# A change to a kernel

A Trainium2 kernel in Tile for eight cores. Each change is traced through the code before it is run; then its result is given, and at the end why.

## The inputs

From the reference program:

~~~python
D_MODEL = 1024
BATCH = 1
SEQ = 512
DEPTH = 1
GRID_W = 64
N_META = 16
NA_HEADS = 8
NA_HEAD_DIM = 64
NA_WIN_ROWS = 8
NA_WIN_COLS = 16
DIFF_HEADS = 4
DIFF_HEAD_DIM = 64
NA_WIDTH = NA_HEADS * NA_HEAD_DIM
DIFF_WIDTH = DIFF_HEADS * 2 * DIFF_HEAD_DIM
N_BRANCH = 2
IN_SPLITS = (NA_WIDTH, NA_WIDTH, NA_WIDTH, DIFF_WIDTH, DIFF_WIDTH, DIFF_WIDTH, D_MODEL, D_MODEL)
IN_COLS = sum(IN_SPLITS)
D_FF = -(-(8 * D_MODEL) // (3 * 256)) * 256
Q_BLOCK = 128
ROPE_THETA = 10000.0
NORM_EPS = 1e-6
SUBLN_EPS = 1e-5
kernel_name = "hybrid_natten_diffattn_gated_block"
_drawn_inputs = setup_float32
def setup_float32(seed: int = 0) -> dict:
    key = jax.random.key(0)
    ks = jax.random.split(key, 20)
    f32 = jnp.float32
    def nrm(k, shape, scale):
        return jax.random.normal(k, shape, f32) * scale
    return {
        "x": nrm(ks[0], (BATCH, SEQ, D_MODEL), 1.0),
        "meta_tokens": nrm(ks[1], (N_META, D_MODEL), 1.0),
        "mix_norm": 1.0 + nrm(ks[2], (DEPTH, D_MODEL), 0.02),
        "w_in": nrm(ks[3], (DEPTH, D_MODEL, IN_COLS), D_MODEL ** -0.5),
        "na_rpb": nrm(ks[4], (DEPTH, NA_HEADS, 2 * NA_WIN_ROWS - 1, 2 * NA_WIN_COLS - 1), 0.1),
        "lambda_q1": nrm(ks[5], (DEPTH, DIFF_HEAD_DIM), 0.1),
        "lambda_k1": nrm(ks[6], (DEPTH, DIFF_HEAD_DIM), 0.1),
        "lambda_q2": nrm(ks[7], (DEPTH, DIFF_HEAD_DIM), 0.1),
        "lambda_k2": nrm(ks[8], (DEPTH, DIFF_HEAD_DIM), 0.1),
        "diff_subln": 1.0 + nrm(ks[9], (DEPTH, 2 * DIFF_HEAD_DIM), 0.02),
        "w_na_out": nrm(ks[10], (DEPTH, NA_WIDTH, D_MODEL), NA_WIDTH ** -0.5),
        "w_diff_out": nrm(ks[11], (DEPTH, DIFF_WIDTH, D_MODEL), DIFF_WIDTH ** -0.5),
        "w_o": nrm(ks[12], (DEPTH, D_MODEL, D_MODEL), D_MODEL ** -0.5),
        "ffn_norm": 1.0 + nrm(ks[13], (DEPTH, D_MODEL), 0.02),
        "w_gate": nrm(ks[14], (DEPTH, D_MODEL, D_FF), D_MODEL ** -0.5),
        "w_up": nrm(ks[15], (DEPTH, D_MODEL, D_FF), D_MODEL ** -0.5),
        "w_down": nrm(ks[16], (DEPTH, D_FF, D_MODEL), D_FF ** -0.5),
        "final_norm": 1.0 + nrm(ks[17], (D_MODEL,), 0.02),
    }
def setup_float32(seed=0):
    import zlib
    import numpy as np
    out = dict(_drawn_inputs(seed))
    spreads = {}
    factors = {'mix_norm': 3.299,
     'na_rpb': 8.0,
     'lambda_q1': 8.0,
     'lambda_k2': 3.286,
     'diff_subln': 5.661,
     'ffn_norm': 3.968,
     'final_norm': 2.868}
    for name, (base, spread) in spreads.items():
        noise = np.random.default_rng([zlib.crc32(name.encode()), seed]).standard_normal(out[name].shape)
        drawn = base * np.exp(spread * noise) if base else spread * noise
        out[name] = __import__('jax').numpy.asarray(drawn.astype(out[name].dtype))
    for name, factor in factors.items():
        out[name] = (out[name] * factor).astype(out[name].dtype)
    return out
def setup_inputs():
    return {k: jnp.asarray(v).astype(jnp.bfloat16) for k, v in setup_float32(0).items()}
~~~

## The kernel

This version passes the check below.

~~~python
import numpy as np
import ml_dtypes
import concourse.bass as bass
from concourse import mybir
BF = mybir.dt.bfloat16
FH = mybir.dt.float16
F32 = mybir.dt.float32
OP = mybir.AluOpType
AF = mybir.ActivationFunctionType
AX = mybir.AxisListType
COMPUTE = {mybir.EngineType.PE, mybir.EngineType.Activation, mybir.EngineType.DVE, mybir.EngineType.Pool, mybir.EngineType.SP}
GROUPS = [list(range(8))]
ALL = ("core_a", "core_b", "hbm")
PARTS = [(0, 16), (16, 32), (48, 16)]
BAND = [0, 1, 3, 4]
ORDER = """
pk0:P pmk:P pmn:P c16m:D pk1:P kNm:D pe0:P bias0:G bias2:D c16:D pcol:P bias1:D pe1:P rc:A uvk:D pdk:P kN:D qN:D pq:P kD:A sn1:P c16q:D uvq:D sn2:P
mn1:D pdq:P mn2:D en1:A v0:P qD:D en2:A nn1:D sd01:P cv0:A nn2:D sd11:P md01:D sn0:P tn2:P md11:D ed01:A v2:P mn0:D ed11:A cn2:D sd10:P cv2:D v3:P
en0:A md10:D nn0:D sd00:P ed10:A sn3:P cv3:D md00:D vm:P v1:P nd1:D cvm:A ed00:A mn3:D vo:P cv1:A nd0:D en3:A td1:P cvo:A nn3:D td0:P cd1:A tn3:P
cd0:A pgs:P tn0:P cn3:D tn1:P gall:A cn0:D po:P cn1:D pon:P osq:A od:A pss:P g1a:P maN0:D rs:D maN1:A pow:G g0a:P dg2:D prb:P g0b:P maD:D ra:G g1b:P
gt0:D th0:A napD:D napG:G tpx:P gt1:D pdf:P rg0:G xT:A th1:A pn0:P rg1:G pn1:P m20:D m10:D mm0:D pxa:P m21:D m11:D mm1:D pxb:P
"""
KIND = [0, 1, 1, 2]
def input_shard_spec():
    return {
        "na_rpb": (None, ALL, None, None),
        "w_gate": (None, None, ALL),
        "w_up": (None, None, ALL),
        "w_down": (None, ALL, None),
    }
def _consts():
    half = 32
    inv = 10000.0 ** (-np.arange(half, dtype=np.float64) / half)
    grid = 16 + np.arange(512).reshape(8, 8, 8).transpose(1, 0, 2).reshape(512)
    pos = np.concatenate([grid, np.arange(16)])
    ang = pos[None, :] * inv[:, None]
    c = np.concatenate([np.cos(ang)] * 4, 0)
    s = np.concatenate([np.sin(ang), -np.sin(ang)] * 2, 0)
    kk = np.stack([c, s], 1)
    g = 0.125 * kk[:, :, 0:512].reshape(128, 2, 64, 2, 4)
    ropeq = np.stack([g[:, :, :, e].reshape(128, 512) for e in range(2)], 0).reshape(256, 512)
    eye = np.eye(128)
    perm = np.zeros((128, 128))
    perm[np.arange(128), np.arange(128) ^ 32] = 1.0
    tabh = np.concatenate([eye, perm], 1).astype(np.float16)
    ropek = kk.reshape(128, 1056).astype(np.float16)
    p = 127 - np.arange(128)
    qq = 8 * (p // 64) + p % 8
    m = np.zeros((128, 2, 3, 32))
    for y, (j, b) in enumerate([(0, 0), (1, 8), (3, 32)]):
        qc = 16 * j + qq
        cs = np.clip(qc - 8, 0, 48)
        kc = b + np.arange(32)
        ok = (kc[None, :] >= cs[:, None]) & (kc[None, :] < cs[:, None] + 16)
        m[:, 0, y] = ok
        m[:, 1, y] = np.where(ok, 0.0, -1e30)
    tabb = np.concatenate([eye, eye[::-1], m.reshape(128, 192), np.tile(np.eye(32), (4, 4)), np.tile(np.eye(16), (8, 4))], 1).astype(ml_dtypes.bfloat16)
    return tabh, ropek, ropeq.astype(np.float16), tabb
def kernel(tc, ins, outs):
    nc = tc.nc
    pid = nc.sync.partition_id()
    par = pid % 2
    tabh_np, ropek_np, ropeq_np, tabb_np = _consts()
    tabh_d = nc.inline_tensor(tabh_np, name="tabh")
    ropek_d = nc.inline_tensor(ropek_np, name="ropek")
    ropeq_d = nc.inline_tensor(ropeq_np, name="ropeq")
    tabb_d = nc.inline_tensor(tabb_np, name="tabb")
    x = ins["x"][0]
    w_in = ins["w_in"][0].rearrange("(k p) c -> p k c", p=128)
    def kp(ap):
        return ap.rearrange("(k p) c -> p k c", p=128)
    with tc.sbuf_pool(name="main", bufs=1) as P, tc.tile_pool(name="scr", bufs=1, space=bass.MemoryType.DRAM) as D:
        hg = [P.tile([128, 4, 8, 64], FH, name=f"hg{h}") for h in range(2)]
        rb = P.tile([128, 8, 64], FH, name="rb")
        rg = [P.tile([128, 8, 64], FH, name=f"rg{i}") for i in range(2)]
        ra = P.tile([128, 8, 64], FH, name="ra")
        xh = [P.tile([128, 8, 8, T], FH, name=f"xh{p}") for p, (o, T) in enumerate(PARTS)]
        r2 = P.tile([128, 8, 64], FH, name="r2")
        yr = [P.tile([128, 8, 8, T], BF, name=f"yr{p}") for p, (o, T) in enumerate(PARTS)]
        oa = [P.tile([4 * T, 8, 256], BF, name=f"oa{p}") for p, (o, T) in enumerate(PARTS)]
        tabb = P.tile([128, 640], BF, name="tabb_s")
        xl = P.tile([64, 1024], BF, name="xl")
        xl2 = P.tile([64, 1024], BF, name="xl2")
        xm = P.tile([16, 1024], BF, name="xm")
        gv = P.tile([17, 128], BF, name="gv")
        z = P.tile([16, 64], BF, name="z")
        zd = D.tile([16, 64], BF, name="zd")
        tabh = P.tile([128, 256], FH, name="tabh_s")
        ropek = P.tile([128, 2, 528], FH, name="ropek_s")
        ropeq = P.tile([128, 2, 256], FH, name="ropeq_s")
        wn = P.tile([128, 8, 128], BF, name="wn")
        wk = P.tile([128, 8, 128], BF, name="wk")
        wq = P.tile([128, 8, 128], BF, name="wq")
        wv = P.tile([128, 8, 192], BF, name="wv")
        wga = P.tile([128, 8, 256], BF, name="wga")
        bz = P.tile([128, 8, 64], BF, name="bz")
        lamv = P.tile([128, 4, 64], BF, name="lamv")
        wna = P.tile([128, 4, 1024], BF, name="wna")
        wdf = P.tile([128, 4, 1024], BF, name="wdf")
        wo = P.tile([128, 8, 1024], BF, name="wo")
        wg = P.tile([128, 8, 352], BF, name="wg")
        wu = P.tile([128, 8, 352], BF, name="wu")
        wd = P.tile([128, 3, 1024], BF, name="wd")
        hd = (pid // 2) * 128
        xr = x.rearrange("(r c) d -> r c d", r=8)
        nc.gpsimd.memset(z[:], 0.0)
        dum = P.tile([128, 1], F32, name="dum")
        nc.vector.memset(dum[:], 0.0)
        nc.scalar.activation(dum[:], dum[:], AF.Exp)
        nc.sync.dma_start(out=xl[:], in_=xr[:, bass.ds(pid * 8, 8), :])
        nc.scalar.dma_start(out=tabb[:], in_=tabb_d[:, :])
        nc.scalar.dma_start(out=gv[0:8], in_=ins["mix_norm"][0].rearrange("(k p) -> k p", p=128))
        nc.scalar.dma_start(out=xm[:], in_=ins["meta_tokens"][:, :])
        nc.scalar.dma_start(out=tabh[:], in_=tabh_d[:, :])
        nc.gpsimd.dma_start(out=z[0:15, 16:47], in_=ins["na_rpb"][0, 0])
        for i, n in enumerate(["lambda_q1", "lambda_q2", "lambda_k1", "lambda_k2"]):
            nc.gpsimd.dma_start(out=lamv[:, i, :], in_=ins[n][0:1, :].to_broadcast([128, 64]))
        nc.sync.dma_start(out=wn[:, :, 0:64], in_=w_in[:, :, bass.ds(pid * 64, 64)])
        nc.sync.dma_start(out=wn[:, :, 64:128], in_=w_in[:, :, bass.ds(pid * 64 + 512, 64)])
        nc.sync.dma_start(out=zd[:], in_=z[:])
        nc.sync.dma_start(out=wk[:], in_=w_in[:, :, bass.ds(hd + 2048, 128)])
        zap = zd[:]
        for a in range(2):
            src = bass.AP(tensor=zap.tensor, offset=zap.offset + 8 * a, ap=[[64, 8], [1, 8], [1, 512]])
            nc.sync.dma_start(out=bz[64 * a:64 * a + 64].rearrange("p a b -> p (a b)"), in_=src)
        grow = {T: P.tile([4 * T, 256], BF, name=f"grow{T}") for T in (16, 32)}
        def late_loads():
            nc.sync.dma_start(out=ropek[:].rearrange("p a t -> p (a t)"), in_=ropek_d[:, :])
            nc.sync.dma_start(out=wq[:], in_=w_in[:, :, bass.ds(hd + 1536, 128)])
            nc.sync.dma_start(out=ropeq[:].rearrange("p a t -> p (a t)"), in_=ropeq_d[bass.ds(par * 128, 128), :])
            nc.sync.dma_start(out=wv[:, :, 64:192], in_=w_in[:, :, bass.ds(hd + 2560, 128)])
            nc.sync.dma_start(out=wv[:, :, 0:64], in_=w_in[:, :, bass.ds(pid * 64 + 1024, 64)])
            nc.sync.dma_start(out=gv[16:17], in_=ins["diff_subln"][0:1, :])
            nc.sync.dma_start(out=gv[8:16], in_=ins["ffn_norm"][0].rearrange("(k p) -> k p", p=128))
            nc.sync.dma_start(out=wga[:], in_=w_in[:, :, bass.ds(pid * 256 + 3072, 256)])
            nc.sync.dma_start(out=xl2[:], in_=x[bass.ds(pid * 64, 64), :])
            nc.sync.dma_start(out=wdf[:], in_=kp(ins["w_diff_out"][0]))
            nc.sync.dma_start(out=wna[:], in_=kp(ins["w_na_out"][0]))
            nc.sync.dma_start(out=wo[:, 0:8:2], in_=kp(ins["w_o"][0])[:, 0:8:2])
            nc.sync.dma_start(out=wo[:, 1:8:2], in_=kp(ins["w_o"][0])[:, 1:8:2])
        def loads_after_gate1():
            nc.sync.dma_start(out=wg[:], in_=kp(ins["w_gate"][0]))
            nc.sync.dma_start(out=wu[:], in_=kp(ins["w_up"][0]))
        def loads_after_merge():
            nc.sync.dma_start(out=wd[:, 0:2], in_=kp(ins["w_down"][0][0:256]))
            nc.sync.dma_start(out=wd[0:96, 2], in_=ins["w_down"][0][256:352])
            for T in (16, 32):
                for q in range(4):
                    nc.sync.dma_start(out=grow[T][T * q:T * q + T], in_=ins["final_norm"][256 * q:256 * q + 256].rearrange("(o d) -> o d", o=1).to_broadcast([T, 256]))
        identb = tabb[:, 0:128]
        flip = tabb[:, 128:256]
        mask = tabb[:, 256:448].rearrange("p (a y c) -> p a y c", a=2, y=3)
        identh = tabh[:, 0:128]
        permh = tabh[:, 128:256]
        mhalf = P.tile([128, 2], F32, name="mhalf")
        nc.vector.memset(mhalf[:], -0.5)
        onesb = P.tile([128, 512], BF, name="onesb")
        nc.vector.memset(onesb[:], 1.0)
        onesh = P.tile([128, 128], FH, name="onesh")
        nc.vector.memset(onesh[:], 1.0)
        pn = [P.tile([128, 384], FH, name=f"pn{t}") for t in range(4)]
        pa = [P.tile([128, 640], FH, name=f"pa{t}") for t in range(2)]
        vtm = P.tile([128, 192], FH, name="vtm")
        nc.gpsimd.memset(vtm[:], 0.0)
        for t in range(4):
            nc.gpsimd.memset(pn[t][:, 272:384], 0.0)
        for t in range(2):
            nc.gpsimd.memset(pa[t][:, 528:640], 0.0)
        vn = P.tile([128, 6, 64], FH, name="vn")
        va = P.tile([128, 4, 192], FH, name="va")
        mg = [P.tile([128, 8, 64], FH, name=f"mg{i}") for i in range(2)]
        ma = P.tile([128, 8, 64], FH, name="ma")
        hl = P.tile([128, 8, 64], FH, name="hl")
        hm = P.tile([128, 8, 16], FH, name="hm")
        qN = P.tile([64, 512], FH, name="qN")
        kN = P.tile([64, 528], FH, name="kN")
        qD = P.tile([128, 256], FH, name="qD")
        kD = P.tile([128, 528], FH, name="kD")
        xT = P.tile([128, 8, 64], BF, name="xT")
        x1 = [P.tile([128, 8, T], BF, name=f"x1{p}") for p, (o, T) in enumerate(PARTS)]
        xg = [P.tile([128, 8, T], FH, name=f"xg{p}") for p, (o, T) in enumerate(PARTS)]
        rall = P.tile([64, 2], F32, name="rall")
        nc.vector.memset(rall[:], 1.0)
        nlam = P.tile([128, 1], F32, name="nlam")
        gall = P.tile([128, 17], F32, name="gall")
        gmix = P.tile([128, 8], FH, name="gmix")
        fold = {T: P.tile([4 * T, 4 * T], F32, name=f"fold{T}") for T in (16, 32)}
        nc.gpsimd.tensor_copy(fold[32][:], tabb[:, 448:576])
        nc.gpsimd.tensor_copy(fold[16][:], tabb[0:64, 576:640])
        shared = [hg[0], hg[1], rb, ra, rg[0], rg[1], r2] + xh + yr + oa
        with tc.collective(replica_groups=GROUPS, sems=16, shared_outs=[t[:] for t in shared]) as cc:
            def flat(ap):
                n = len(ap.shape)
                return ap if n == 3 else ap.rearrange("p s a f -> p s (a f)")
            def gather(i, dst, src, pat="R p f -> S p R f"):
                inc = cc.remote_dma_broadcast_einops(dst, src, remote_sem=cc.sems[i], repeat=pat)
                cc.wait_inc(cc.sems[i], inc, acquire=[dst])
            def a2a(i, dst, src):
                inc = cc.remote_dma_broadcast_einops(flat(dst), flat(src), remote_sem=cc.sems[i], rearrange="R P S F -> S P R F")
                cc.wait_inc(cc.sems[i], inc, acquire=[dst])
            with tc.manual_schedule(engines=COMPUTE), tc.psum_pool(name="ps1", bufs=4) as PS, tc.sbuf_pool(name="w1", bufs=2) as W:
                warm = PS.tile([128, 512], F32, tag="sd", name="warm", bufs=2)
                def dummy(n):
                    for i in range(n):
                        nc.tensor.matmul(warm[:], onesb[:, 0:128], onesb[:], start=True, stop=True)
                ppar = nc.tensor.partition_id() % 2
                vpar = nc.vector.partition_id() % 2
                dummy(4)
                pgm = PS.tile([128, 8], BF, tag="mm", name="pgm")
                nc.tensor.transpose(pgm[:], gv[0:8, :], identb[0:8, 0:8])
                nc.vector.tensor_copy(gmix[:], pgm[:])
                dummy(2)
                tp = PS.tile([128, 8, 64], BF, tag="mm", name="tp")
                for k in range(8):
                    nc.tensor.transpose(tp[:, k, :], xl[:, 128 * k:128 * k + 128], identb[0:64, 0:64])
                dummy(6)
                for h in range(2):
                    sl = slice(4 * h, 4 * h + 4)
                    nc.vector.tensor_tensor(hl[:, sl], tp[:, sl], gmix[:, sl].unsqueeze(2).to_broadcast([128, 4, 64]), OP.mult)
                    gather(h, hg[h][:], hl[:, sl], "R p k f -> S p k R f")
                junk = W.tile([64, 1024], BF, tag="junk", name="junk")
                nc.scalar.activation(junk[:], xl[:], AF.Square, accum_out=rall[:, 0:1])
                junk2 = W.tile([16, 1024], BF, tag="junk", name="junk2")
                nc.scalar.activation(junk2[:], xm[:], AF.Square, accum_out=rall[0:16, 1:2])
                nc.vector.tensor_scalar(rall[:], rall[:], 1.0 / 1024, 1e-6, OP.mult, OP.add)
                nc.gpsimd.tensor_tensor(rall[:], rall[:], mhalf[0:64], OP.pow)
                dgl = W.tile([64, 80], FH, tag="dg", name="dgl")
                nc.vector.tensor_scalar(dgl[:, 0:64], identh[0:64, 0:64], rall[:, 0:1], None, OP.mult)
                nc.vector.tensor_scalar(dgl[:, 64:80], identh[0:64, 0:16], rall[:, 1:2], None, OP.mult)
                prl = PS.tile([128, 80], F32, tag="mm", name="prl")
                nc.tensor.matmul(prl[:], onesh[0:64, :], dgl[:], start=True, stop=True)
                rl = P.tile([128, 80], FH, name="rl")
                nc.vector.tensor_copy(rl[:], prl[:])
                gather(2, rb[:], rl[:, 0:64])
                nc.vector.tensor_copy(ropek[0:1, 0, 0:1], rl[0:1, 0:1])
                late_loads()
                rm = rl[:, 64:80]
                tpm = PS.tile([128, 8, 16], BF, tag="mm", name="tpm")
                for k in range(8):
                    nc.tensor.transpose(tpm[:, k, :], xm[:, 128 * k:128 * k + 128], identb[0:16, 0:16])
                nc.vector.tensor_tensor(hm[:], tpm[:], gmix[:].unsqueeze(2).to_broadcast([128, 8, 16]), OP.mult)
                def hs(k, a=slice(0, 8), c=slice(0, 64)):
                    return hg[k // 4][:, k % 4, a, c]
                def lambdas():
                    lprod = W.tile([128, 2, 64], F32, tag="lp", name="lprod")
                    lsum = W.tile([128, 2], F32, tag="ls", name="lsum")
                    nc.vector.tensor_tensor(lprod[:], lamv[:, 0:2, :], lamv[:, 2:4, :], OP.mult)
                    nc.vector.reduce_sum(lsum[:], lprod[:], axis=AX.X)
                    nc.scalar.activation(lsum[:], lsum[:], AF.Exp)
                    nc.vector.tensor_tensor(nlam[:], lsum[:, 1:2], lsum[:, 0:1], OP.subtract)
                    nc.vector.tensor_scalar(nlam[:], nlam[:], -0.2, None, OP.add)
                lambdas()
                bt = P.tile([128, 3, 4, 8, 8], BF, name="bt")
                def bias(y, eng):
                    o = [16, 8, 0][y]
                    bv = bt[:, y].rearrange("p b r c -> p r b c")
                    mv = [mask[:, i, y].rearrange("p (b c) -> p b c", b=4).unsqueeze(1).to_broadcast([128, 8, 4, 8]) for i in range(2)]
                    eng.tensor_tensor(bv, bz[:, :, o:o + 32].rearrange("p r (b c) -> p r b c", b=4), mv[0], OP.mult)
                    eng.tensor_tensor(bv, bv, mv[1], OP.add)
                rbf = rb[:].rearrange("p r c -> p (r c)")
                rbq = rb[:].rearrange("p b (r c) -> p (b r) c", c=8)
                e0 = identh[:, 0:1]
                st = {}
                ops = {}
                rc = W.tile([128, 8], F32, tag="rc", name="rc")
                c16 = W.tile([128, 528], FH, tag="c16", name="c16")
                uvk = W.tile([128, 2, 528], FH, tag="uvk", name="uvk")
                c16q = W.tile([128, 256], FH, tag="c16q", name="c16q")
                uvq = W.tile([128, 2, 256], FH, tag="uvq", name="uvq")
                ptn = P.tile([128, 4, 3, 128], FH, name="ptn")
                ptd = P.tile([128, 5, 2, 128], FH, name="ptd")
                osq = W.tile([128, 256], BF, tag="osq", name="osq")
                od = W.tile([128, 256], F32, tag="od", name="od")
                rs = W.tile([128, 2], F32, tag="rs", name="rs")
                dg2 = W.tile([128, 2, 128], FH, tag="dg2", name="dg2")
                def op(f):
                    ops[f.__name__] = f
                    return f
                def copy(e, out, in_, scale=None):
                    if scale is None:
                        (nc.scalar.copy if e == "A" else nc.vector.tensor_copy)(out, in_)
                    elif e == "A":
                        nc.scalar.activation(out, in_, AF.Copy, scale=scale)
                    else:
                        nc.vector.tensor_scalar(out, in_, scale, None, OP.mult)
                def psum(shape, dtype, name, tag="mm"):
                    st[name] = PS.tile(shape, dtype, tag=tag, name=name, bufs=2 if tag == "sd" else 4)
                    return st[name]
                def small(name):
                    return W.tile([128, 1], F32, tag=name, name=name, bufs=8)
                def proj(out, w, lo, hi):
                    for k in range(lo, hi):
                        nc.tensor.matmul(out, w[:, k, :], hs(k), start=k == 0, stop=k == 7)
                def meta(out, w):
                    for k in range(8):
                        nc.tensor.matmul(out, w[:, k, :], hm[:, k, :], start=k == 0, stop=k == 7)
                ops["pe0"] = lambda e: proj(psum([128, 512], F32, "pe")[:], wn, 0, 4)
                ops["pe1"] = lambda e: proj(st["pe"][:], wn, 4, 8)
                ops["pmn"] = lambda e: meta(psum([128, 16], F32, "pmn")[:], wn)
                ops["pk0"] = lambda e: proj(psum([128, 512], F32, "pk")[:], wk, 0, 4)
                ops["pk1"] = lambda e: proj(st["pk"][:], wk, 4, 8)
                ops["pmk"] = lambda e: meta(psum([128, 16], F32, "pmk")[:], wk)
                @op
                def pcol(e):
                    t = psum([128, 8], F32, "pcol", "sd")
                    for i in range(7):
                        nc.tensor.matmul(t[:, i:i + 1], rb[:, i:i + 2, :].rearrange("p a b -> p (a b)"), e0, start=True, stop=True)
                    nc.tensor.matmul(t[0:16, 7:8], rm, e0, start=True, stop=True)
                @op
                def rc_(e):
                    copy(e, rc[:, 0:7], st["pcol"][:, 0:7])
                    copy(e, rc[0:16, 7:8], st["pcol"][0:16, 7:8])
                ops["rc"] = rc_
                ops["qN"] = lambda e: nc.vector.scalar_tensor_tensor(qN[:], st["pe"][0:64], 0.125, rbf[0:64], OP.mult, OP.mult)
                ops["kN"] = lambda e: nc.vector.tensor_tensor(kN[:, 0:512], st["pe"][64:128], rbf[64:128], OP.mult)
                ops["kNm"] = lambda e: nc.vector.tensor_tensor(kN[:, 512:528], st["pmn"][64:128], rm[64:128], OP.mult)
                for y in range(3):
                    ops[f"bias{y}"] = lambda e, y=y: bias(y, nc.vector if e == "D" else nc.gpsimd)
                ops["c16"] = lambda e: nc.vector.tensor_tensor(c16[:, 0:512], st["pk"][:], rbf, OP.mult)
                ops["c16m"] = lambda e: nc.vector.tensor_tensor(c16[:, 512:528], st["pmk"][:], rm, OP.mult)
                ops["uvk"] = lambda e: nc.vector.tensor_tensor(uvk[:], ropek[:], c16[:].unsqueeze(1).to_broadcast([128, 2, 528]), OP.mult)
                @op
                def pdk(e):
                    t = psum([128, 1024], F32, "pdk", "sd")
                    for i, m in enumerate((identh, permh)):
                        nc.tensor.matmul(t[:, 0:512], m, uvk[:, i, 0:512], start=i == 0, stop=i == 1)
                    for i, m in enumerate((identh, permh)):
                        nc.tensor.matmul(t[:, 512:528], m, uvk[:, i, 512:528], start=i == 0, stop=i == 1)
                ops["kD"] = lambda e: copy(e, kD[:], st["pdk"][:, 0:528])
                @op
                def pq(e):
                    t = psum([128, 256], F32, "pq")
                    for k in range(8):
                        nc.tensor.matmul(t[:], wq[:, k, :], hg[k // 4][:, k % 4].rearrange("p b (r c) -> p (b r) c", c=8)[:, :, bass.ds(ppar * 4, 4)], start=k == 0, stop=k == 7)
                ops["c16q"] = lambda e: nc.vector.tensor_tensor(c16q[:].rearrange("p (g c) -> p g c", c=4), st["pq"][:].rearrange("p (g c) -> p g c", c=4), rbq[:, :, bass.ds(vpar * 4, 4)], OP.mult)
                ops["uvq"] = lambda e: nc.vector.tensor_tensor(uvq[:], ropeq[:], c16q[:].unsqueeze(1).to_broadcast([128, 2, 256]), OP.mult)
                @op
                def pdq(e):
                    t = psum([128, 256], F32, "pdq")
                    for i, m in enumerate((identh, permh)):
                        nc.tensor.matmul(t[:], m, uvq[:, i, :], start=i == 0, stop=i == 1)
                ops["qD"] = lambda e: copy(e, qD[:], st["pdq"][:])
                def sn(j):
                    s = psum([128, 272], F32, f"sn{j}")
                    lhs = qN[:, 128 * j:128 * j + 128]
                    nc.tensor.matmul(s[:, 0:256], lhs, kN[:, 64 * BAND[j]:64 * BAND[j] + 256], start=True, stop=False)
                    nc.tensor.matmul(s[:, 0:256], flip, bt[:, KIND[j]].rearrange("p b r c -> p (b r c)"), start=False, stop=True)
                    nc.tensor.matmul(s[:, 256:272], lhs, kN[:, 512:528], start=True, stop=True)
                def rowmax(n, w):
                    nm = st["m" + n] = small("nm")
                    nc.vector.tensor_reduce(nm[:], st["s" + n][:, 0:w], AX.X, OP.max, negate=True)
                def expo(n, w, p):
                    sm = st["z" + n] = small("sm")
                    nc.scalar.activation(p[:, 0:w], st["s" + n][:, 0:w], AF.Exp, bias=st["m" + n][:], accum_out=sm[:])
                def nn(j):
                    sm = st[f"zn{j}"]
                    nc.vector.reciprocal(sm[:], sm[:])
                    nc.vector.tensor_scalar(pn[j][:, 0:272], pn[j][:, 0:272], sm[:], None, OP.mult)
                def tn(j):
                    t = psum([128, 3, 128], FH, f"tn{j}")
                    for kb in range(3):
                        nc.tensor.transpose(t[:, kb, :], pn[j][:, 128 * kb:128 * kb + 128], identh)
                for j in range(4):
                    ops[f"sn{j}"] = lambda e, j=j: sn(j)
                    ops[f"mn{j}"] = lambda e, j=j: rowmax(f"n{j}", 272)
                    ops[f"en{j}"] = lambda e, j=j: expo(f"n{j}", 272, pn[j])
                    ops[f"nn{j}"] = lambda e, j=j: nn(j)
                    ops[f"tn{j}"] = lambda e, j=j: tn(j)
                    ops[f"cn{j}"] = lambda e, j=j: copy(e, ptn[:, j], st[f"tn{j}"][:])
                def sd(t, c):
                    lo = 64 * c
                    s = psum([128, 1024], F32, f"sd{t}{c}", "sd")
                    qs = qD[lo:lo + 64, 128 * t:128 * t + 128]
                    nc.tensor.matmul(s[:, 0:512], qs, kD[lo:lo + 64, 0:512], start=True, stop=True)
                    nc.tensor.matmul(s[:, 512:528], qs, kD[lo:lo + 64, 512:528], start=True, stop=True)
                def ed(t, c):
                    p = st["p", t, c] = W.tile([128, 528], FH, tag=f"pc{c}", name="pc")
                    expo(f"d{t}{c}", 528, p)
                def nd(t):
                    s0, s1 = st[f"zd{t}0"], st[f"zd{t}1"]
                    p0, p1 = st["p", t, 0], st["p", t, 1]
                    nc.vector.reciprocal(s0[:], s0[:])
                    nc.vector.reciprocal(s1[:], s1[:])
                    nc.vector.tensor_scalar(p0[:], p0[:], s0[:], None, OP.mult)
                    nc.vector.tensor_tensor(s1[:], s1[:], nlam[:], OP.mult)
                    nc.vector.scalar_tensor_tensor(pa[t][:, 0:528], p1[:], s1[:], p0[:], OP.mult, OP.add)
                def td(t):
                    tpp = psum([128, 5, 128], FH, f"td{t}", "sd")
                    for kb in range(5):
                        nc.tensor.transpose(tpp[:, kb, :], pa[t][:, 128 * kb:128 * kb + 128], identh)
                for t in range(2):
                    for c in range(2):
                        ops[f"sd{t}{c}"] = lambda e, t=t, c=c: sd(t, c)
                        ops[f"md{t}{c}"] = lambda e, t=t, c=c: rowmax(f"d{t}{c}", 528)
                        ops[f"ed{t}{c}"] = lambda e, t=t, c=c: ed(t, c)
                    ops[f"nd{t}"] = lambda e, t=t: nd(t)
                    ops[f"td{t}"] = lambda e, t=t: td(t)
                    ops[f"cd{t}"] = lambda e, t=t: copy(e, ptd[:, :, t, :], st[f"td{t}"][:])
                def ht(k, i):
                    return hs(k, slice(i, i + 2)).rearrange("p a b -> p (a b)")
                def v(i):
                    t = psum([128, 192], F32, f"v{i}")
                    for k in range(8):
                        nc.tensor.matmul(t[:], ht(k, 2 * i), wv[:, k, :], start=k == 0, stop=k == 7)
                for i in range(4):
                    ops[f"v{i}"] = lambda e, i=i: v(i)
                    ops[f"cv{i}"] = lambda e, i=i: copy(e, va[:, i, :], st[f"v{i}"][:], rc[:, 2 * i:2 * i + 1])
                @op
                def vm(e):
                    t = psum([16, 192], F32, "vm")
                    for k in range(8):
                        nc.tensor.matmul(t[:], hm[:, k, :], wv[:, k, :], start=k == 0, stop=k == 7)
                ops["cvm"] = lambda e: copy(e, vtm[0:16, :], st["vm"][:], rc[0:16, 7:8])
                @op
                def vo(e):
                    t = psum([128, 3, 64], F32, "vo")
                    for i in range(3):
                        for k in range(8):
                            nc.tensor.matmul(t[:, i, :], ht(k, 2 * i + 1), wv[:, k, 0:64], start=k == 0, stop=k == 7)
                @op
                def cvo(e):
                    for i in range(3):
                        copy(e, vn[:, 2 * i + 1, :], st["vo"][:, i, :], rc[:, 2 * i + 1:2 * i + 2])
                ops["pgs"] = lambda e: nc.tensor.transpose(psum([128, 17], BF, "pgs")[:], gv[:], identb[0:17, 0:17])
                ops["gall"] = lambda e: copy(e, gall[:], st["pgs"][:])
                @op
                def po(e):
                    t = psum([128, 256], F32, "po")
                    for kb in range(5):
                        nc.tensor.matmul(t[:], va[:, kb, 64:192] if kb < 4 else vtm[:, 64:192], ptd[:, kb].rearrange("p t q -> p (t q)"), start=kb == 0, stop=kb == 4)
                ops["osq"] = lambda e: nc.scalar.activation(osq[:], st["po"][:], AF.Square)
                ops["od"] = lambda e: copy(e, od[:], st["po"][:], gall[:, 16:17])
                @op
                def pss(e):
                    t = psum([128, 2], F32, "pss")
                    for i in range(2):
                        nc.tensor.matmul(t[:, i:i + 1], osq[:, 128 * i:128 * i + 128], onesb[:, 0:1], start=True, stop=True)
                ops["rs"] = lambda e: nc.vector.tensor_scalar(rs[:], st["pss"][:], 1.0 / 128, 1e-5, OP.mult, OP.add)
                ops["pow"] = lambda e: nc.gpsimd.tensor_tensor(rs[:], rs[:], mhalf[:], OP.pow)
                ops["dg2"] = lambda e: [nc.vector.tensor_scalar(dg2[:, i, :], identh, rs[:, i:i + 1], 0.8, OP.mult, OP.mult) for i in range(2)]
                ops["prb"] = lambda e: nc.tensor.matmul(psum([128, 256], F32, "prb")[:], onesh[:], dg2[:].rearrange("p a b -> p (a b)"), start=True, stop=True)
                ops["maD"] = lambda e: nc.vector.tensor_tensor(ma[:, :, 0:32].rearrange("p s (b c) -> p b s c", c=4), od[:].rearrange("p (b s c) -> p b s c", b=8, c=4),
                                                               st["prb"][:].rearrange("p (b s c) -> p b s c", b=8, c=4), OP.mult)
                @op
                def pon(e):
                    t = psum([64, 8, 64], F32, "pon")
                    for j in range(4):
                        for kb in range(3):
                            i = BAND[j] + 2 * kb
                            lhs = vtm[:, 0:64] if kb == 2 else va[:, i // 2, 0:64] if i % 2 == 0 else vn[:, i, :]
                            nc.tensor.matmul(t[:, 2 * j:2 * j + 2].rearrange("p s c -> p (s c)"), lhs, ptn[:, j, kb, :], start=kb == 0, stop=kb == 2)
                for u in range(2):
                    ops[f"maN{u}"] = lambda e, u=u: copy(e, ma[64 * u:64 * u + 64, :, 32:64].rearrange("p s (b c) -> p b s c", c=4),
                                                         st["pon"][:].rearrange("p b (s c) -> p b s c", c=8)[:, :, :, 4 * u:4 * u + 4])
                ops["ra"] = lambda e: a2a(3, ra[:], ma[:])
                for i in range(2):
                    ops[f"g{i}a"] = lambda e, i=i: proj(psum([128, 512], F32, f"g{i}")[:], wga[:, :, 128 * i:128 * i + 128], 0, 4)
                    ops[f"g{i}b"] = lambda e, i=i: proj(st[f"g{i}"][:], wga[:, :, 128 * i:128 * i + 128], 4, 8)
                def gt(i):
                    t = st["gt", i] = W.tile([128, 512], F32, tag="gt", name="gt")
                    nc.vector.tensor_tensor(t[:], st[f"g{i}"][:], rbf, OP.mult)
                def th(i):
                    for u in range(2):
                        nc.scalar.activation(mg[i][:, :, 32 * u:32 * u + 32].rearrange("p s (b c) -> p b s c", c=4),
                                             st["gt", i][:].rearrange("p (b s c) -> p b s c", b=8, c=8)[:, :, :, 4 * u:4 * u + 4], AF.Tanh, scale=0.5)
                def rg_(i):
                    a2a(4 + i, rg[i][:], mg[i][:])
                    if i == 1:
                        nc.gpsimd.tensor_copy(wg[0:1, 0, 0:1], mg[1][0:1, 7, 63:64])
                        loads_after_gate1()
                for i in range(2):
                    ops[f"gt{i}"] = lambda e, i=i: gt(i)
                    ops[f"th{i}"] = lambda e, i=i: th(i)
                    ops[f"rg{i}"] = lambda e, i=i: rg_(i)
                @op
                def tpx(e):
                    t = psum([128, 8, 64], BF, "tpx")
                    for k in range(8):
                        nc.tensor.transpose(t[:, k, :], xl2[:, 128 * k:128 * k + 128], identb[0:64, 0:64])
                ops["xT"] = lambda e: copy(e, xT[:], st["tpx"][:])
                nap = P.tile([128, 4, 64], FH, name="nap")
                m2, m1, mm = [[W.tile([128, 4, 64], d, tag=f"{n}{g}", name=f"{n}{g}") for g in range(2)] for n, d in (("mb", F32), ("mc", F32), ("mm", BF))]
                def nap_(u, eng):
                    for e in range(2):
                        eng(nap[64 * e:64 * e + 64, :, 32 * u:32 * u + 32], ra[64 * u:64 * u + 64, e::2, 32:64])
                ops["napD"] = lambda e: nap_(0, nc.vector.tensor_copy)
                ops["napG"] = lambda e: nap_(1, nc.gpsimd.tensor_copy)
                @op
                def pdf(e):
                    t = psum([128, 8, 64], F32, "pdf")
                    for d in range(8):
                        for k in range(4):
                            nc.tensor.matmul(t[:, d, :], wdf[:, k, 128 * d:128 * d + 128], ra[:, 2 * k:2 * k + 2, 0:32], start=k == 0, stop=k == 3)
                def pna(g):
                    t = psum([128, 4, 64], F32, f"pn{g}")
                    for d in range(4):
                        for k in range(4):
                            c = 256 * d + 128 * g
                            nc.tensor.matmul(t[:, d, :], wna[:, k, c:c + 128], nap[:, k, :], start=k == 0, stop=k == 3)
                for g in range(2):
                    ops[f"pn{g}"] = lambda e, g=g: pna(g)
                    ops[f"m2{g}"] = lambda e, g=g: nc.vector.scalar_tensor_tensor(m2[g][:], rg[g][:, 4:8], 1.0, st["pdf"][:, g::2], OP.add, OP.mult)
                    ops[f"m1{g}"] = lambda e, g=g: nc.vector.scalar_tensor_tensor(m1[g][:], rg[g][:, 0:4], 1.0, st[f"pn{g}"][:], OP.add, OP.mult)
                    ops[f"mm{g}"] = lambda e, g=g: nc.vector.tensor_tensor(mm[g][:], m1[g][:], m2[g][:], OP.add)
                def px(kg):
                    t = psum([128, 8, 64], F32, "px") if kg == 0 else st["px"]
                    for d in range(8):
                        for k in range(4):
                            nc.tensor.matmul(t[:, d, :], wo[:, 2 * k + kg, 128 * d:128 * d + 128], mm[kg][:, k, :].rearrange("p (h b c) -> p b h c", h=2, c=4),
                                             start=kg == 0 and k == 0 and d == 0, stop=kg == 1 and k == 3 and d == 7, skip_group_check=True)
                ops["pxa"] = lambda e: px(0)
                ops["pxb"] = lambda e: px(1)
                for step in ORDER.split():
                    name, e = step.split(":")
                    ops[name](e)
                px = st["px"]
                dummy(8)
                xsq = W.tile([128, 8, 64], BF, tag="xsq", name="xsq")
                for p, (o, T) in enumerate(PARTS):
                    sl = slice(o, o + T)
                    nc.vector.scalar_tensor_tensor(x1[p][:], px[:, :, sl], 0.5, xT[:, :, sl], OP.mult, OP.add)
                    nc.vector.tensor_tensor(xg[p][:], x1[p][:], gall[:, 8:16].unsqueeze(2).to_broadcast([128, 8, T]), OP.mult)
                    nc.scalar.activation(xsq[:, :, sl], x1[p][:], AF.Square)
                    if p == 0:
                        gather(6, xh[0][:], xg[0][:], "R p k f -> S p R k f")
                        nc.gpsimd.tensor_copy(wd[0:1, 0, 0:1], xg[0][0:1, 0, 0:1])
                        loads_after_merge()
                pr = PS.tile([64, 1], F32, tag="mm", name="pr")
                for k in range(8):
                    nc.tensor.matmul(pr[:], xsq[:, k, :], onesb[:, 0:1], start=k == 0, stop=k == 7)
                rx = W.tile([64, 1], F32, tag="rx", name="rx")
                nc.vector.tensor_scalar(rx[:], pr[:], 1.0 / 1024, 1e-6, OP.mult, OP.add)
                nc.gpsimd.tensor_tensor(rx[:], rx[:], mhalf[0:64, 0:1], OP.pow)
                dummy(4)
                dg3 = W.tile([64, 64], FH, tag="dg3", name="dg3")
                nc.vector.tensor_scalar(dg3[:], identh[0:64, 0:64], rx[:], None, OP.mult)
                prx = PS.tile([128, 64], F32, tag="mm", name="prx")
                nc.tensor.matmul(prx[:], onesh[0:64, :], dg3[:], start=True, stop=True)
                rxb = W.tile([128, 64], FH, tag="rxb", name="rxb")
                nc.scalar.copy(rxb[:], prx[:])
                gather(9, r2[:], rxb[:])
                gather(7, xh[1][:], xg[1][:], "R p k f -> S p R k f")
                gather(8, xh[2][:], xg[2][:], "R p k f -> S p R k f")
                dummy(7)
            with tc.psum_pool(name="ps3", bufs=3, reuse_waits="tile") as PS, tc.sbuf_pool(name="w3", bufs=2) as W:
                act, un, red = {}, {}, {}
                def mm(p, f):
                    o, T = PARTS[p]
                    m = 128 if f < 2 else 96
                    if f == 0:
                        act[p] = W.tile([128, 3, 8 * T], BF, tag=f"act{p}", name="act", bufs=1)
                    pgu = PS.tile([128, 2, 8, T], F32, tag="pg", name="pgu")
                    for i, w in enumerate((wg, wu)):
                        for k in range(8):
                            nc.tensor.matmul(pgu[:m, i], w[:, k, 128 * f:128 * f + m], xh[p][:, :, k, :], start=k == 0, stop=k == 7)
                    un[p, f] = pgu
                def e1(p, f):
                    o, T = PARTS[p]
                    m = 128 if f < 2 else 96
                    rv = r2[:, :, o:o + T]
                    gs = W.tile([128, 8, T], F32, tag="gs", name="gs")
                    nc.vector.tensor_tensor(gs[:m], un[p, f][:m, 0], rv[:m], OP.mult)
                    th = W.tile([128, 8, T], F32, tag="th", name="th")
                    nc.scalar.activation(th[:m], gs[:m], AF.Tanh, scale=0.5)
                    gr = W.tile([128, 8, T], F32, tag="gr", name="gr")
                    nc.gpsimd.tensor_tensor(gr[:m], gs[:m], rv[:m], OP.mult)
                    un[p, f, 1] = th, gr
                def e2(p, f):
                    o, T = PARTS[p]
                    m = 128 if f < 2 else 96
                    th, gr = un[p, f, 1]
                    sg = W.tile([128, 8, T], F32, tag="sg", name="sg")
                    nc.vector.scalar_tensor_tensor(sg[:m], th[:m], 1.0, gr[:m], OP.add, OP.mult)
                    nc.vector.scalar_tensor_tensor(act[p][:m, f, :].rearrange("p (s t) -> p s t", s=8), sg[:m], 0.5, un[p, f][:m, 1], OP.mult, OP.mult)
                def down(p, hook=None):
                    o, T = PARTS[p]
                    ym = W.tile([128, 8, 8, T], BF, tag=f"ym{p}", name="ym", bufs=1)
                    pys = {}
                    steps = [(0, 0), (0, 1), (1, 0), (1, 1), (2, 0), (2, 1), (0, 2), (1, 2), (2, 2), (3, 0), (3, 1), (3, 2)]
                    for d, f in steps:
                        if hook is not None and (d, f) == (0, 2):
                            hook()
                        if f == 0:
                            pys[d] = PS.tile([128, 2, 8 * T], F32, tag="py", name="py")
                        py = pys[d]
                        m = 128 if f < 2 else 96
                        for e in range(2):
                            nc.tensor.matmul(py[:, e], wd[:m, f, 256 * d + 128 * e:256 * d + 128 * e + 128], act[p][:m, f, :],
                                             start=f == 0 and e == 0, stop=f == 2 and e == 1, skip_group_check=True)
                        if f == 2:
                            (nc.vector.tensor_copy if d % 2 == 0 else nc.scalar.copy)(ym[:, :, 2 * d:2 * d + 2, :].rearrange("p s e f -> p e s f"), py[:].rearrange("p e (s f) -> p e s f", s=8))
                    a2a(10 + p, yr[p][:], ym[:])
                def red_a(p):
                    o, T = PARTS[p]
                    pz = PS.tile([128, 8, T], F32, tag="pg", name="pz")
                    nc.tensor.matmul(pz[:], identb, x1[p][:], start=True, stop=False)
                    for s in range(8):
                        nc.tensor.matmul(pz[:], identb, yr[p][:, s], start=False, stop=s == 7)
                    yb = W.tile([128, 2, 4, T], BF, tag="yb", name="yb")
                    nc.vector.tensor_copy(yb[:], pz[:].rearrange("p (q e) t -> p e q t", e=2))
                    red[p] = yb
                def red_b(p):
                    o, T = PARTS[p]
                    n, yb = 4 * T, red[p]
                    pf = PS.tile([n, 256], F32, tag="pf", name="pf", bufs=1)
                    for e in range(2):
                        nc.tensor.matmul(pf[:, 128 * e:128 * e + 128], yb[:, e].rearrange("p q t -> p (q t)"), identb, start=True, stop=True)
                    junk = W.tile([n, 256], BF, tag="junk", name="junk3")
                    ss = W.tile([n, 1], F32, tag="ss", name="ss")
                    nc.scalar.activation(junk[:], pf[:, 0:256], AF.Square, accum_out=ss[:])
                    pg = W.tile([n, 256], F32, tag="pg", name="pg4")
                    nc.vector.tensor_tensor(pg[:], pf[:, 0:256], grow[T][:], OP.mult)
                    red[p] = pf, ss, pg
                def red_c(p):
                    o, T = PARTS[p]
                    n = 4 * T
                    pf, ss, pg = red[p]
                    pfs = PS.tile([n, 1], F32, tag="pfs", name="pfs", bufs=1)
                    nc.tensor.matmul(pfs[:], fold[T][0:n, 0:n], ss[:], start=True, stop=True)
                    ro = W.tile([n, 1], F32, tag="ro", name="ro")
                    nc.vector.tensor_scalar(ro[:], pfs[:], 1.0 / 1024, 1e-6, OP.mult, OP.add)
                    nc.gpsimd.tensor_tensor(ro[:], ro[:], mhalf[0:n, 0:1], OP.pow)
                    of = W.tile([n, 256], BF, tag="of", name="of")
                    nc.vector.tensor_scalar(of[:], pg[:], ro[:], None, OP.mult)
                    gather(13 + p, oa[p][:], of[:])
                def store(p):
                    o, T = PARTS[p]
                    ov = outs[0][0].rearrange("(r h) (q d) -> q h r d", r=8, q=4)
                    for q in range(4):
                        eng = nc.sync if q % 2 == 0 or p < 1 else nc.scalar
                        eng.dma_start(out=ov[q, o:o + T], in_=oa[p][T * q:T * q + T])
                with tc.manual_schedule(engines=COMPUTE):
                    mm(0, 0)
                    mm(0, 1)
                    e1(0, 0)
                    mm(0, 2)
                    e1(0, 1)
                    e2(0, 0)
                    mm(1, 0)
                    e1(0, 2)
                    e2(0, 1)
                    e2(0, 2)
                    down(0)
                    e1(1, 0)
                    mm(1, 1)
                    e2(1, 0)
                    e1(1, 1)
                    mm(1, 2)
                    e2(1, 1)
                    e1(1, 2)
                    mm(2, 0)
                    e2(1, 2)
                    e1(2, 0)
                    down(1)
                    e2(2, 0)
                    mm(2, 1)
                    e1(2, 1)
                    red_a(0)
                    mm(2, 2)
                    e2(2, 1)
                    e1(2, 2)
                    e2(2, 2)
                    red_b(0)
                    down(2, lambda: (red_c(0), red_a(1)))
                    store(0)
                    red_b(1)
                    red_a(2)
                    red_c(1)
                    red_b(2)
                    red_c(2)
                    store(1)
                    store(2)
~~~

## The check

Each version is built for the chip and then run in the instruction-level simulator with its race detector on. The run must end, and the outputs must be finite and agree with the reference within bounds. A version can fail by a data race, a semaphore race, a deadlock, NaN or inf, wrong values, a read of memory that it has not written, or a refusal by the build. The simulator fills memory that was never written with NaN and refuses most reads of bytes that still belong to an earlier tile. Tile gives a tile its slot at its first write; tiles of one tag take their slots in the order in which the code first writes them, while other ready work may be reordered; a deadlock over slots is found when the kernel is built.

## Change 1, to the kernel above

~~~diff
--- before.py
+++ after.py
@@ -14,11 +14,12 @@
 PARTS = [(0, 16), (16, 32), (48, 16)]
 BAND = [0, 1, 3, 4]
 ORDER = """
-pk0:P pmk:P pmn:P c16m:D pk1:P kNm:D pe0:P bias0:G bias2:D c16:D pcol:P bias1:D pe1:P rc:A uvk:D pdk:P kN:D qN:D pq:P kD:A sn1:P c16q:D uvq:D sn2:P
-mn1:D pdq:P mn2:D en1:A v0:P qD:D en2:A nn1:D sd01:P cv0:A nn2:D sd11:P md01:D sn0:P tn2:P md11:D ed01:A v2:P mn0:D ed11:A cn2:D sd10:P cv2:D v3:P
-en0:A md10:D nn0:D sd00:P ed10:A sn3:P cv3:D md00:D vm:P v1:P nd1:D cvm:A ed00:A mn3:D vo:P cv1:A nd0:D en3:A td1:P cvo:A nn3:D td0:P cd1:A tn3:P
-cd0:A pgs:P tn0:P cn3:D tn1:P gall:A cn0:D po:P cn1:D pon:P osq:A od:A pss:P g1a:P maN0:D rs:D maN1:A pow:G g0a:P dg2:D prb:P g0b:P maD:D ra:G g1b:P
-gt0:D th0:A napD:D napG:G tpx:P gt1:D pdf:P rg0:G xT:A th1:A pn0:P rg1:G pn1:P m20:D m10:D mm0:D pxa:P m21:D m11:D mm1:D pxb:P
+pk0:P0 pmk:P1 pmn:P2 c16m:D pk1:P kNm:D pcol:P0 bias0:D bias2:G pe0:P3 rc:A bias1:D c16:D pe1:P uvk:D pdk:P1 kN:D pq:P1 kD:A qN:D sn3:P2 c16q:D uvq:D
+sn0:P0 mn3:D pdq:P3 mn0:D en3:A v0:P1 qD:D en0:A nn3:D sd01:P0 cv0:A nn0:D sd10:P1 md01:D vm:P2 sn1:P3 cvm:A md10:D ed01:A v3:P0 mn1:D ed10:A sd11:P0
+cv3:D v1:P1 en1:A md11:D nn1:D sd00:P1 ed11:A tn0:P2 cv1:D v2:P0 md00:D cn0:A nd1:D ed00:A sn2:P3 vo:P1 cv2:D mn2:D nd0:D en2:A td1:P0 cvo:A nn2:D
+td0:P1 cd1:A tn3:P2 cd0:A pgs:P0 tn1:P3 cn3:D tn2:P1 gall:A cn1:D po:P2 cn2:D pon:P0 osq:A od:A pss:P3 g0a:P1 maN0:D rs:D maN1:A pow:G g1a:P2 dg2:D
+prb:P3 g0b:P maD:D ra:G g1b:P gt0:D th0:A napD:D napG:G tpx:P0 gt1:D pdf:P3 rg0:G xT:A th1:A pn0:P1 rg1:G pn1:P2 m20:D m10:D mm0:D pxa:P0 m21:D m11:D
+mm1:D pxb:P
 """
 KIND = [0, 1, 1, 2]
 def input_shard_spec():
@@ -199,18 +200,18 @@
                 inc = cc.remote_dma_broadcast_einops(flat(dst), flat(src), remote_sem=cc.sems[i], rearrange="R P S F -> S P R F")
                 cc.wait_inc(cc.sems[i], inc, acquire=[dst])
             with tc.manual_schedule(engines=COMPUTE), tc.psum_pool(name="ps1", bufs=4) as PS, tc.sbuf_pool(name="w1", bufs=2) as W:
-                warm = PS.tile([128, 512], F32, tag="sd", name="warm", bufs=2)
+                warm = PS.tile([128, 512], F32, tag="sd1", name="warm", bufs=1)
                 def dummy(n):
                     for i in range(n):
                         nc.tensor.matmul(warm[:], onesb[:, 0:128], onesb[:], start=True, stop=True)
                 ppar = nc.tensor.partition_id() % 2
                 vpar = nc.vector.partition_id() % 2
                 dummy(4)
-                pgm = PS.tile([128, 8], BF, tag="mm", name="pgm")
+                pgm = PS.tile([128, 8], BF, tag="mm0", name="pgm", bufs=1)
                 nc.tensor.transpose(pgm[:], gv[0:8, :], identb[0:8, 0:8])
                 nc.vector.tensor_copy(gmix[:], pgm[:])
                 dummy(2)
-                tp = PS.tile([128, 8, 64], BF, tag="mm", name="tp")
+                tp = PS.tile([128, 8, 64], BF, tag="mm1", name="tp", bufs=1)
                 for k in range(8):
                     nc.tensor.transpose(tp[:, k, :], xl[:, 128 * k:128 * k + 128], identb[0:64, 0:64])
                 dummy(6)
@@ -227,7 +228,7 @@
                 dgl = W.tile([64, 80], FH, tag="dg", name="dgl")
                 nc.vector.tensor_scalar(dgl[:, 0:64], identh[0:64, 0:64], rall[:, 0:1], None, OP.mult)
                 nc.vector.tensor_scalar(dgl[:, 64:80], identh[0:64, 0:16], rall[:, 1:2], None, OP.mult)
-                prl = PS.tile([128, 80], F32, tag="mm", name="prl")
+                prl = PS.tile([128, 80], F32, tag="mm2", name="prl", bufs=1)
                 nc.tensor.matmul(prl[:], onesh[0:64, :], dgl[:], start=True, stop=True)
                 rl = P.tile([128, 80], FH, name="rl")
                 nc.vector.tensor_copy(rl[:], prl[:])
@@ -235,7 +236,7 @@
                 nc.vector.tensor_copy(ropek[0:1, 0, 0:1], rl[0:1, 0:1])
                 late_loads()
                 rm = rl[:, 64:80]
-                tpm = PS.tile([128, 8, 16], BF, tag="mm", name="tpm")
+                tpm = PS.tile([128, 8, 16], BF, tag="mm3", name="tpm", bufs=1)
                 for k in range(8):
                     nc.tensor.transpose(tpm[:, k, :], xm[:, 128 * k:128 * k + 128], identb[0:16, 0:16])
                 nc.vector.tensor_tensor(hm[:], tpm[:], gmix[:].unsqueeze(2).to_broadcast([128, 8, 16]), OP.mult)
@@ -284,7 +285,7 @@
                     else:
                         nc.vector.tensor_scalar(out, in_, scale, None, OP.mult)
                 def psum(shape, dtype, name, tag="mm"):
-                    st[name] = PS.tile(shape, dtype, tag=tag, name=name, bufs=2 if tag == "sd" else 4)
+                    st[name] = PS.tile(shape, dtype, tag=tag + st.get("slot", "0"), name=name, bufs=1)
                     return st[name]
                 def small(name):
                     return W.tile([128, 1], F32, tag=name, name=name, bufs=8)
@@ -512,8 +513,10 @@
                 ops["pxb"] = lambda e: px(1)
                 for step in ORDER.split():
                     name, e = step.split(":")
-                    ops[name](e)
+                    st["slot"] = e[1:]
+                    ops[name](e[0])
                 px = st["px"]
+                warm = PS.tile([128, 512], F32, tag="sd0", name="warm2", bufs=1)
                 dummy(8)
                 xsq = W.tile([128, 8, 64], BF, tag="xsq", name="xsq")
                 for p, (o, T) in enumerate(PARTS):
@@ -525,7 +528,7 @@
                         gather(6, xh[0][:], xg[0][:], "R p k f -> S p R k f")
                         nc.gpsimd.tensor_copy(wd[0:1, 0, 0:1], xg[0][0:1, 0, 0:1])
                         loads_after_merge()
-                pr = PS.tile([64, 1], F32, tag="mm", name="pr")
+                pr = PS.tile([64, 1], F32, tag="mm0", name="pr", bufs=1)
                 for k in range(8):
                     nc.tensor.matmul(pr[:], xsq[:, k, :], onesb[:, 0:1], start=k == 0, stop=k == 7)
                 rx = W.tile([64, 1], F32, tag="rx", name="rx")
@@ -534,7 +537,7 @@
                 dummy(4)
                 dg3 = W.tile([64, 64], FH, tag="dg3", name="dg3")
                 nc.vector.tensor_scalar(dg3[:], identh[0:64, 0:64], rx[:], None, OP.mult)
-                prx = PS.tile([128, 64], F32, tag="mm", name="prx")
+                prx = PS.tile([128, 64], F32, tag="mm1", name="prx", bufs=1)
                 nc.tensor.matmul(prx[:], onesh[0:64, :], dg3[:], start=True, stop=True)
                 rxb = W.tile([128, 64], FH, tag="rxb", name="rxb")
                 nc.scalar.copy(rxb[:], prx[:])
~~~

### Trace

1. The hunks, in order.
 - `ORDER` is replaced. PE steps that allocate PSUM now carry a slot digit, the `sn` steps run 3, 0, 1, 2, the diff tiles run 01, 10, 11, 00, and some steps change engine (`bias0` and `bias2` swap G and D, `cv1` A to D, `cn0` D to A).
 - `warm` moves to tag `sd1` with `bufs=1`.
 - `pgm`, `tp`, `prl`, `tpm` move to `mm0`, `mm1`, `mm2`, `mm3`, each with `bufs=1`.
 - `psum()` builds its tag as `tag + st.get("slot", "0")` with `bufs=1`.
 - The driver loop sets `st["slot"] = e[1:]` and passes `e[0]`.
 - A second `warm` (`warm2`) is made on `sd0`.
 - `pr` goes to `mm0` and `prx` to `mm1`.

2. Does every allocating step have a digit? One without would make a bare tag `mm` or `sd`, beyond the space. `pk0 pmk pmn pcol pe0 pdk pq pdq`, the four `sn`, four `sd`, four `v`/`vm`/`vo` groups, `td0 td1`, four `tn`, `pgs po pon pss g0a g1a prb tpx pdf pn0 pn1 pxa` all have one. The digitless PE steps `pk1 pe1 g0b g1b pxb` take their tile from `st[...]`. Only the six intended tags arise.

3. Banks. The largest `mm*` tile is 512 fp32 (`pk`, `pe`, `g0`, `px`), 2048 bytes, one bank. The largest `sd*` tile is [128,1024] fp32, 4096 bytes, two banks; `sd0` gets it from `sd01`, `sd1` from `pdk`. The sum is 4 + 2·2 = 8 banks, which is what PSUM has per partition, and the old 4·1 + 2·2 was equal.

4. Can a single-buffer tag deadlock? In a fixed engine order, a new tile's first write must follow, in the text, every access of the tag's former tile. `mm0`: `pgm`, read by the `gmix` copy; `pk`, read by `c16`, before `sn0`; `sn0`, read by `mn0` and `en0`, before `v3`; `cv3` before `v2`; `cv2` before `pgs`; `gall` before `pon`; `maN0`, `maN1` before `tpx`; `xT` before `pxa`; the three `x1` reads of `px` before `pr`. No reader is late.

5. `mm1`: `tp`, read by both `hl` products; `pmk`, `c16m` before `pq`; `c16q` before `v0`; `cv0` before `v1`; `cv1` before `vo`; `cvo` before `tn2`; `cn2` before `g0a`; `gt0` before `pn0`; `m10` before `prx`. The tightest is `cn2:D pon:P0 osq:A od:A pss:P3 g0a:P1`, and `cn2` still comes first.

6. `mm2`: `prl`, read by the `rl` copy; `pmn`, `kNm` before `sn3`; `mn3`, `en3` before `vm`; `cvm` before `tn0`; `cn0` before `tn3`; `cn3` before `po`; `osq`, `od` before `g1a`; `gt1` before `pn1`. `mm3`: `tpm`, read by `hm`; `pe`, `kN` and `qN` before `pdq`; `qD` before `sn1`; `en1` before `sn2`; `en2` before `tn1`; `cn1` before `pss`; `rs` before `prb`; `maD` before `pdf`. Both chains run forward.

7. `sd0`: `pcol`, `rc` before `sd01`; `ed01` before `sd11`; `ed11` before `td1`; `cd1` before `warm2`. `sd1`: old `warm`; `kD` before `sd10`; `ed10` before `sd00`; `ed00` before `td0`. Old `warm` must have no access after `pdk`: `dummy` reads the variable when called, and the calls after `ORDER` come after `warm = PS.tile(... name="warm2" ...)`, so they write `sd0`. Had the name stayed bound to the old tile, `pdk` would have waited on `dummy(8)`; the rebinding closes this.

8. Is each value written before it is read in the new order? `sn3` needs `bt[:, 2]`, `qN`, `kN`: `bias2:G`, `kN:D`, `kNm:D`, `qN:D` all precede. `sn0` needs `bias0`, `sn1` and `sn2` need `bias1`; all are in the first row. `sd01` needs `qD` and `kD`, both earlier. `nd1` follows `ed10` and `ed11`; `nd0` follows `ed01` and `ed00`. Each `tn` follows its `nn`, each `td` its `nd`.

9. `po` reads all of `va`, `vtm` and `ptd`: `cv0 cv3 cv1 cv2`, `cvm`, `cd1 cd0` precede. `pon` reads all of `ptn` and the odd `vn`: `cn0 cn3 cn1 cn2` and `cvo` precede. `od` needs `gall`, traced before `po`. `ra` follows `maN0`, `maN1`, `maD`. `m20` follows `rg0` and `pdf`, `m21` follows `rg1`. `cvm` writes `vtm[0:16]` over the earlier memset, so its other rows are zero.

10. Scratch slots. `pc0` serves `ed10` and `ed00`, `pc1` serves `ed01` and `ed11`, two buffers each and two tiles each. `nm` and `sm` have eight buffers for eight rowmaxes and eight exponentials. Nothing there is reused.

11. Accumulation groups. The Trainium skill's PSUM page says a first matmul of a group clears the written bits of its whole bank and quadrants. Interleaved open groups are `pk` (`mm0`) around `pmk`, `pmn`; `pe` (`mm3`) around `c16`'s neighbours; `g0` (`mm1`) and `g1` (`mm2`) around `prb` (`mm3`). Each is alone in its bank. `pxa` and `pxb` remain adjacent in `mm0`. No partial sum loses its bits.

12. Engines. `bias2` on GpSimd touches only `bt`, `bz`, `mask`, all SBUF, and it writes a slice apart from those of `bias0` and `bias1`. `cn0` on ScalarE and `cv1` on VectorE read PSUM and write fp16 SBUF, which is legal; `rc` is a [P,1] fp32 scalar. `e[0]` keeps the tests `e == "A"` and `e == "D"` exact, where the whole `P0` is used by no lambda.

13. Collectives. The sends still come in the order `ra`, `rg0`, `rg1` on semaphores 3, 4, 5, and each destination is written once. `loads_after_gate1` still hangs on the `wg` copy after `mg[1]`. Does moving `pcol` ahead of `pe0` make a core wait on a peer that waits back? The gather into `rb` is issued by every core before `ORDER` starts, so no circle forms.

14. Weighing. No fault was met. The riskiest new access is `pdk` taking `sd1` from `warm`, closed by the rebinding before `dummy(8)`; next is the single-buffer chain of `mm1`, closed at `cn2` before `g0a`. Arithmetic is unchanged apart from engine placement. The forecast is that the version passes.

Verdict before the run: it passes the check (chance of passing: 94 in 100).

### Result

The version passed the check.

## Why change 1 passed

A near version deadlocked:

~~~text
concourse.bass_interp.DeadlockException: Deadlock detected!
Tile pdk_377 (needed by I-378, InstMatmult from kernel.py::327) is waiting for a slot of tag 'sd1' of pool 'ps1' (bufs=1); all of that tag's slots are held by warm_220.
If the tiles on a line above must be live at the same time, raise bufs= for their tag or give some of them another tag.
Core 0, ins I-379, InstMatmult from kernel.py::327 deadlocked waiting for instruction I-378, InstMatmult from kernel.py::327 to start in instruction I-379
Core 0, ins I-380, InstMatmult from kernel.py::329 deadlocked waiting for instruction I-379, InstMatmult from kernel.py::327 to start in instruction I-380
[cut]
~~~

From that version to this one:

~~~diff
--- before.py
+++ after.py
@@ -517,4 +517,5 @@
                     ops[name](e[0])
                 px = st["px"]
+                warm = PS.tile([128, 512], F32, tag="sd0", name="warm2", bufs=1)
                 dummy(8)
                 xsq = W.tile([128, 8, 64], BF, tag="xsq", name="xsq")
~~~

The change could most easily have broken at `warm`. It now takes the single slot of `sd1` (`bufs=1`), and `dummy(4)` writes it before `ORDER` starts; the diff tile `pdk:P1` needs that slot next. A tile's slot is released only after all its accessors, and `dummy` looks up `warm` when called. The calls `dummy(8)`, `dummy(4)` and `dummy(7)` come after the whole of `ORDER`. On the fixed TensorE order they stand behind `pdk`.

`warm = PS.tile([128, 512], F32, tag="sd0", name="warm2", bufs=1)` rebinds the name, so those late calls write `sd0`. Old `warm` then has its last access before `pdk`. `sd0` is free by then: its former tile is `td1`, read by `cd1`, well before `pxb`.

The near version lacks only that line, and its message names the waiter and the holder: "Tile pdk_377 (needed by I-378 ...) is waiting for a slot of tag 'sd1' ... held by warm_220". The slot would open after late `dummy` calls that come behind `pdk` in TensorE order.

In the kernel before change 1, `sd` had `bufs=2`: `warm` could keep one slot throughout while `pcol`, `pdk` and the rest took turns in the other. With `bufs=1` that spare slot is gone. The rule comes from Tile's release of a tile after all accessors, and the message confirms it.

The trace in hindsight. The forecast was right. Step 7 decided it: it put the late `dummy` calls on `sd0` and named `pdk` waiting on `dummy(8)` as the alternative; the near version's message shows `pdk` waiting for the slot that `warm` holds.

Three steps contain a false count or claim. Step 2 says "four `v`/`vm`/`vo` groups"; there are six allocating steps, `v0` to `v3`, `vm` and `vo`, all with a digit. Step 11 lists `pe` among "Interleaved open groups"; between `pe0:P3` and `pe1:P` stand only `rc:A bias1:D c16:D`, so no other TensorE work falls inside it. Step 4 says that a new tile's first write "must follow, in the text, every access of the tag's former tile". That order is enough but not needed: in the kernel before change 1, `sd11:P` stands before `md01:D` and `ed01:A`, which read `sd01`, while `warm` holds the other `sd` slot, and that kernel passes, because neither reader waits for `sd11`. None of the three changes the outcome.

The pass settles the single-slot chains of steps 4 to 7 for the build and simulator. No chip run is printed.

To carry over. When PSUM tiles are moved from a shared tag to single-buffer tags, list the last access of every tile, including writes through a helper that looks up its tile when called. Check that no such access comes behind the first write of the tag's next tile, either in one engine's fixed order or through a chain of waits; in straight code (no loop, `If` or `tc.block()`) it is enough that each last access stands before that write in the text.
